# Splitting the last expert gather around the second block's attention, and moving part of the dense expert up-projections ahead of the dense loop

A Trainium2 kernel in Tile, reviewed for correctness before it was run.

## The reference

~~~python
import jax, jax.numpy as jnp
from jax import lax
import numpy as np
D_MODEL = 1024
BATCH = 1
SEQ = 512
DEPTH = 1
MIX_WIDTH = D_MODEL
RET_HEADS = 4
RET_DK = MIX_WIDTH // (2 * RET_HEADS)
RET_DV = MIX_WIDTH // (2 * RET_HEADS)
RET_WIDTH = RET_HEADS * RET_DV
RET_CHUNK = 128
DIFF_HEADS = 4
DIFF_DQK = MIX_WIDTH // (4 * DIFF_HEADS)
DIFF_DV = 2 * DIFF_DQK
DIFF_WIDTH = DIFF_HEADS * DIFF_DV
Q_BLOCK = 128
IN_SPLITS = [RET_HEADS * RET_DK, RET_HEADS * RET_DK, RET_WIDTH, RET_WIDTH,
             DIFF_HEADS * 2 * DIFF_DQK, DIFF_HEADS * 2 * DIFF_DQK, DIFF_WIDTH]
IN_COLS = sum(IN_SPLITS)
IN_OFFSETS = [int(o) for o in np.cumsum(IN_SPLITS)[:-1]]
PEER_HEADS = 8
PEER_TOPK = 16
N_KEYS = 128
N_EXPERTS = N_KEYS * N_KEYS
PEER_DQ = 256
PEER_TOKEN_BLOCK = 128
RMS_EPS = 1e-6
NEG_INF = -1e30
def rmsnorm(x, g=None):
    xf = x.astype(jnp.float32)
    y = xf * lax.rsqrt(jnp.mean(xf * xf, axis=-1, keepdims=True) + RMS_EPS)
    if g is not None:
        y = y * g.astype(jnp.float32)
    return y.astype(x.dtype)
def lambda_init(layer_idx):
    return 0.8 - 0.6 * float(np.exp(-0.3 * layer_idx))
def retention(q, k, v):
    B, T, H, dk = q.shape
    dv = v.shape[-1]
    C = RET_CHUNK
    N = T // C
    log_gamma = jnp.log1p(-jnp.exp2(-5.0 - jnp.arange(H, dtype=jnp.float32)))
    def chunks(a):
        return a.astype(jnp.float32).reshape(B, N, C, H, a.shape[-1]).transpose(1, 0, 3, 2, 4)
    qc, kc, vc = chunks(q), chunks(k) * (dk ** -0.5), chunks(v)
    idx = jnp.arange(C, dtype=jnp.float32)
    rel = idx[:, None] - idx[None, :]
    intra = jnp.where(rel >= 0, jnp.exp(log_gamma[:, None, None] * jnp.maximum(rel, 0.0)), 0.0)
    cross = jnp.exp(log_gamma[:, None] * (idx + 1.0))
    kdec = jnp.exp(log_gamma[:, None] * (C - 1.0 - idx))
    cdec = jnp.exp(log_gamma * C)
    def step(S, inp):
        qi, ki, vi = inp
        o = jnp.einsum('bhij,bhjv->bhiv', jnp.einsum('bhid,bhjd->bhij', qi, ki) * intra[None], vi)
        o = o + jnp.einsum('bhid,bhdv->bhiv', qi, S) * cross[None, :, :, None]
        S = S * cdec[None, :, None, None] + jnp.einsum('bhjd,bhjv->bhdv', ki * kdec[None, :, :, None], vi)
        return S, o
    S0 = jnp.zeros((B, H, dk, dv), jnp.float32)
    _, o = lax.scan(step, S0, (qc, kc, vc))
    return o.transpose(1, 0, 3, 2, 4).reshape(B, T, H, dv)
def alibi_slopes(n_heads):
    return jnp.exp2(-8.0 * (jnp.arange(n_heads, dtype=jnp.float32) + 1.0) / n_heads)
def diff_attention(q, k, v, lam):
    B, T, H, _, d = q.shape
    dv = v.shape[-1]
    C = Q_BLOCK
    N = T // C
    qb = (q.astype(jnp.float32) * (d ** -0.5)).reshape(B, N, C, H, 2, d).transpose(1, 0, 3, 4, 2, 5)
    kt = k.astype(jnp.float32).transpose(0, 2, 3, 1, 4)
    vt = v.astype(jnp.float32).transpose(0, 2, 1, 3)
    slopes = alibi_slopes(H)
    kpos = jnp.arange(T)
    def block(args):
        qi, start = args
        qpos = start + jnp.arange(C)
        dist = (qpos[:, None] - kpos[None, :]).astype(jnp.float32)
        bias = jnp.where(dist >= 0, -slopes[:, None, None] * dist, NEG_INF)
        s = jnp.einsum('bhpid,bhpjd->bhpij', qi, kt) + bias[None, :, None]
        p = jax.nn.softmax(s, axis=-1)
        a = p[:, :, 0] - lam * p[:, :, 1]
        return jnp.einsum('bhij,bhjv->bhiv', a, vt)
    o = lax.map(block, (qb, jnp.arange(N) * C))
    return o.transpose(1, 0, 3, 2, 4).reshape(B, T, H, dv)
def peer(xn, wq, subkeys, u, v):
    B, T, D = xn.shape
    xt = xn.reshape(-1, PEER_TOKEN_BLOCK, D)
    K = PEER_TOPK
    def block(xb):
        t = xb.shape[0]
        q = (xb @ wq).reshape(t, PEER_HEADS, 2, PEER_DQ // 2)
        s = jnp.einsum('thpd,hpkd->thpk', q, subkeys).astype(jnp.float32)
        s_top, i_top = lax.top_k(s, K)
        cand = (s_top[:, :, 0, :, None] + s_top[:, :, 1, None, :]).reshape(t, PEER_HEADS, K * K)
        c_top, c_idx = lax.top_k(cand, K)
        i1 = jnp.take_along_axis(i_top[:, :, 0], c_idx // K, axis=-1)
        i2 = jnp.take_along_axis(i_top[:, :, 1], c_idx % K, axis=-1)
        e = i1 * N_KEYS + i2
        g = jax.nn.softmax(c_top, axis=-1)
        ue = jnp.take(u, e, axis=0)
        ve = jnp.take(v, e, axis=0)
        act = jax.nn.gelu(jnp.einsum('thkd,td->thk', ue, xb).astype(jnp.float32), approximate=False)
        return jnp.einsum('thk,thkd->td', (g * act).astype(xb.dtype), ve)
    return lax.map(block, xt).reshape(B, T, D)
def first_inputs(seed: int = 0) -> dict:
    key = jax.random.key(seed)
    ks = jax.random.split(key, 13)
    f = jnp.float32
    x = jax.random.normal(ks[0], (BATCH, SEQ, D_MODEL), f)
    norm_mix_g = 1.0 + 0.02 * jax.random.normal(ks[1], (DEPTH, D_MODEL), f)
    w_in = jax.random.normal(ks[2], (DEPTH, D_MODEL, IN_COLS), f) * D_MODEL ** -0.5
    diff_lambda = 0.1 * jax.random.normal(ks[3], (DEPTH, 4, DIFF_DQK), f)
    diff_subln_g = 1.0 + 0.02 * jax.random.normal(ks[4], (DEPTH, DIFF_DV), f)
    w_out = jax.random.normal(ks[5], (DEPTH, MIX_WIDTH, D_MODEL), f) * MIX_WIDTH ** -0.5
    norm_ffn_g = 1.0 + 0.02 * jax.random.normal(ks[6], (DEPTH, D_MODEL), f)
    peer_wq = jax.random.normal(ks[7], (DEPTH, D_MODEL, PEER_HEADS * PEER_DQ), f) * D_MODEL ** -0.5
    peer_subkeys = jax.random.normal(ks[8], (DEPTH, PEER_HEADS, 2, N_KEYS, PEER_DQ // 2), f) * (PEER_DQ // 2) ** -0.5
    peer_u = jax.random.normal(ks[9], (DEPTH, N_EXPERTS, D_MODEL), f) * D_MODEL ** -0.5
    peer_v = jax.random.normal(ks[10], (DEPTH, N_EXPERTS, D_MODEL), f) * PEER_TOPK ** -0.5
    final_norm_g = 1.0 + 0.02 * jax.random.normal(ks[11], (D_MODEL,), f)
    return {"x": x, "norm_mix_g": norm_mix_g, "w_in": w_in, "diff_lambda": diff_lambda,
            "diff_subln_g": diff_subln_g, "w_out": w_out, "norm_ffn_g": norm_ffn_g,
            "peer_wq": peer_wq, "peer_subkeys": peer_subkeys, "peer_u": peer_u,
            "peer_v": peer_v, "final_norm_g": final_norm_g}
def first_block(x, norm_mix_g, w_in, diff_lambda, diff_subln_g, w_out, norm_ffn_g,
              peer_wq, peer_subkeys, peer_u, peer_v, final_norm_g):
    B, T, D = x.shape
    for l in range(DEPTH):
        h = rmsnorm(x, norm_mix_g[l])
        proj = h @ w_in[l]
        rq, rk, rv, rg, dq, dk, dv = jnp.split(proj, IN_OFFSETS, axis=-1)
        ry = retention(rq.reshape(B, T, RET_HEADS, RET_DK), rk.reshape(B, T, RET_HEADS, RET_DK),
                       rv.reshape(B, T, RET_HEADS, RET_DV))
        ry = rmsnorm(ry).reshape(B, T, RET_WIDTH)
        ret_out = (jax.nn.silu(rg.astype(jnp.float32)) * ry).astype(x.dtype)
        li = lambda_init(l)
        lp = diff_lambda[l].astype(jnp.float32)
        lam = jnp.exp(jnp.sum(lp[0] * lp[1])) - jnp.exp(jnp.sum(lp[2] * lp[3])) + li
        dy = diff_attention(dq.reshape(B, T, DIFF_HEADS, 2, DIFF_DQK), dk.reshape(B, T, DIFF_HEADS, 2, DIFF_DQK),
                            dv.reshape(B, T, DIFF_HEADS, DIFF_DV), lam)
        diff_out = (rmsnorm(dy, diff_subln_g[l]) * (1.0 - li)).reshape(B, T, DIFF_WIDTH).astype(x.dtype)
        x = x + jnp.concatenate([ret_out, diff_out], axis=-1) @ w_out[l]
        x = x + peer(rmsnorm(x, norm_ffn_g[l]), peer_wq[l], peer_subkeys[l], peer_u[l], peer_v[l])
    return rmsnorm(x, final_norm_g)
CHUNK = 64
EPS = 1e-6
N_HEADS_A = 8
N_KV_A = 2
HEAD_DIM = 64
ROT_DIM = HEAD_DIM // 4
ROPE_THETA = 500000.0
N_IDX_HEADS = 8
IDX_DIM = 32
IDX_ROT_DIM = IDX_DIM // 4
TOPK_MAX = 256
WIDTH_A = N_HEADS_A * HEAD_DIM
POOL_WINDOWS = (2, 4, 8, 16)
N_POOL_GROUPS = 4
POOL_GROUP_DIM = 128
WIDTH_B = N_POOL_GROUPS * POOL_GROUP_DIM
N_BRANCHES = 2
SPLIT_SIZES = (
    WIDTH_A,
    N_KV_A * HEAD_DIM,
    N_KV_A * HEAD_DIM,
    N_IDX_HEADS * IDX_DIM,
    IDX_DIM,
    N_IDX_HEADS,
    WIDTH_A,
    WIDTH_B,
    WIDTH_B,
    N_BRANCHES * D_MODEL,
)
D_IN = int(sum(SPLIT_SIZES))
SPLIT_POINTS = [int(s) for s in np.cumsum(SPLIT_SIZES)[:-1]]
def rms_norm(t, g):
    tf = t.astype(jnp.float32)
    tf = tf * lax.rsqrt(jnp.mean(tf * tf, axis=-1, keepdims=True) + EPS)
    return (tf * g.astype(jnp.float32)).astype(t.dtype)
def rope_tables(positions, rot_dim):
    half = rot_dim // 2
    inv_freq = ROPE_THETA ** (-jnp.arange(half, dtype=jnp.float32) / half)
    ang = positions.astype(jnp.float32)[..., None] * inv_freq
    return jnp.cos(ang), jnp.sin(ang)
def apply_partial_rope(t, cos, sin):
    half = cos.shape[-1]
    tf = t.astype(jnp.float32)
    c = cos[:, :, None, :]
    s = sin[:, :, None, :]
    t1 = tf[..., :half]
    t2 = tf[..., half:2 * half]
    out = jnp.concatenate([t1 * c - t2 * s, t1 * s + t2 * c, tf[..., 2 * half:]], axis=-1)
    return out.astype(t.dtype)
def dsa_attention(q, k, v, qi, ki, wi, k_sel):
    B, S = q.shape[0], q.shape[1]
    n_blocks = S // Q_BLOCK
    rep = N_HEADS_A // N_KV_A
    key_chunk = jnp.arange(S) // CHUNK
    scale = HEAD_DIM ** -0.5
    def block(i):
        start = i * Q_BLOCK
        qb = lax.dynamic_slice_in_dim(q, start, Q_BLOCK, axis=1)
        qib = lax.dynamic_slice_in_dim(qi, start, Q_BLOCK, axis=1)
        wib = lax.dynamic_slice_in_dim(wi, start, Q_BLOCK, axis=1)
        q_chunk = (start + jnp.arange(Q_BLOCK)) // CHUNK
        allowed = key_chunk[None, :] <= q_chunk[:, None]
        logits = jnp.einsum('bqhd,bsd->bqhs', qib, ki)
        iscore = jnp.einsum('bqhs,bqh->bqs', jax.nn.relu(logits), wib).astype(jnp.float32)
        iscore = jnp.where(allowed[None], iscore, -jnp.inf)
        _, idx = lax.top_k(iscore, k_sel)
        valid = key_chunk[idx] <= q_chunk[None, :, None]
        kg = jax.vmap(lambda kb, ib: kb[ib])(k, idx)
        vg = jax.vmap(lambda vb, ib: vb[ib])(v, idx)
        qg = qb.reshape(B, Q_BLOCK, N_KV_A, rep, HEAD_DIM)
        s = jnp.einsum('bqgrd,bqkgd->bqgrk', qg, kg).astype(jnp.float32) * scale
        s = jnp.where(valid[:, :, None, None, :], s, -jnp.inf)
        p = jax.nn.softmax(s, axis=-1).astype(v.dtype)
        o = jnp.einsum('bqgrk,bqkgd->bqgrd', p, vg)
        return o.reshape(B, Q_BLOCK, N_HEADS_A * HEAD_DIM)
    out = lax.map(block, jnp.arange(n_blocks))
    return out.transpose(1, 0, 2, 3).reshape(B, S, N_HEADS_A * HEAD_DIM)
def multiscale_pool(u, pool_w, pool_scale):
    B, S = u.shape[0], u.shape[1]
    ug = u.astype(jnp.float32).reshape(B, S, N_POOL_GROUPS, POOL_GROUP_DIM)
    cs = jnp.cumsum(ug, axis=1)
    t = jnp.arange(S)
    outs = []
    for g, w in enumerate(POOL_WINDOWS):
        c = cs[:, :, g]
        lagged = jnp.pad(c, ((0, 0), (w, 0), (0, 0)))[:, :S]
        count = jnp.minimum(t + 1, w).astype(jnp.float32)[None, :, None]
        outs.append((c - lagged) / count - ug[:, :, g])
    pooled = jnp.stack(outs, axis=2).astype(u.dtype)
    mixed = jnp.einsum('bsgc,gcd->bsgd', pooled, pool_w)
    return mixed.reshape(B, S, WIDTH_B) * pool_scale
def second_inputs(seed: int = 0) -> dict:
    key = jax.random.key(seed)
    ks = jax.random.split(key, 13)
    f32 = jnp.float32
    x = jax.random.normal(ks[0], (BATCH, SEQ, D_MODEL), f32)
    offsets = jax.random.randint(ks[1], (BATCH, 1), 0, 100000, dtype=jnp.int32)
    positions = (jnp.arange(SEQ, dtype=jnp.int32)[None, :] + offsets).astype(jnp.int32)
    norm_g = 1.0 + 0.02 * jax.random.normal(ks[2], (DEPTH, D_MODEL), f32)
    w_in = jax.random.normal(ks[3], (DEPTH, D_MODEL, D_IN), f32) * D_MODEL ** -0.5
    merge_bias = 0.02 * jax.random.normal(ks[4], (DEPTH, N_BRANCHES, D_MODEL), f32)
    q_norm_g = 1.0 + 0.02 * jax.random.normal(ks[5], (DEPTH, HEAD_DIM), f32)
    k_norm_g = 1.0 + 0.02 * jax.random.normal(ks[6], (DEPTH, HEAD_DIM), f32)
    pool_w = jax.random.normal(ks[7], (DEPTH, N_POOL_GROUPS, POOL_GROUP_DIM, POOL_GROUP_DIM), f32) * POOL_GROUP_DIM ** -0.5
    pool_scale = 1.0 + 0.1 * jax.random.normal(ks[8], (DEPTH, WIDTH_B), f32)
    w_branch_a = jax.random.normal(ks[9], (DEPTH, WIDTH_A, D_MODEL), f32) * WIDTH_A ** -0.5
    w_branch_b = jax.random.normal(ks[10], (DEPTH, WIDTH_B, D_MODEL), f32) * WIDTH_B ** -0.5
    w_out = jax.random.normal(ks[11], (DEPTH, D_MODEL, D_MODEL), f32) * D_MODEL ** -0.5
    return {"x": x, "positions": positions, "norm_g": norm_g, "w_in": w_in,
            "merge_bias": merge_bias, "q_norm_g": q_norm_g, "k_norm_g": k_norm_g,
            "pool_w": pool_w, "pool_scale": pool_scale, "w_branch_a": w_branch_a,
            "w_branch_b": w_branch_b, "w_out": w_out}
def second_block(x, positions, norm_g, w_in, merge_bias, q_norm_g, k_norm_g, pool_w, pool_scale,
              w_branch_a, w_branch_b, w_out):
    B, S = x.shape[0], x.shape[1]
    k_sel = min(TOPK_MAX, S // 4)
    cos_a, sin_a = rope_tables(positions, ROT_DIM)
    cos_i, sin_i = rope_tables(positions, IDX_ROT_DIM)
    for layer in range(DEPTH):
        h = rms_norm(x, norm_g[layer])
        proj = h @ w_in[layer]
        q, k, v, qi, ki, wi, z_a, u_b, z_b, gates = jnp.split(proj, SPLIT_POINTS, axis=-1)
        q = q.reshape(B, S, N_HEADS_A, HEAD_DIM)
        k = k.reshape(B, S, N_KV_A, HEAD_DIM)
        v = v.reshape(B, S, N_KV_A, HEAD_DIM)
        q = apply_partial_rope(rms_norm(q, q_norm_g[layer]), cos_a, sin_a)
        k = apply_partial_rope(rms_norm(k, k_norm_g[layer]), cos_a, sin_a)
        qi = apply_partial_rope(qi.reshape(B, S, N_IDX_HEADS, IDX_DIM), cos_i, sin_i) * (IDX_DIM ** -0.5)
        ki = apply_partial_rope(ki[:, :, None, :], cos_i, sin_i)[:, :, 0, :]
        wi = wi * (N_IDX_HEADS ** -0.5)
        a = dsa_attention(q, k, v, qi, ki, wi, k_sel) * jax.nn.silu(z_a)
        b = multiscale_pool(u_b, pool_w[layer], pool_scale[layer]) * jax.nn.silu(z_b)
        g = jax.nn.sigmoid(gates.reshape(B, S, N_BRANCHES, D_MODEL) + merge_bias[layer])
        y = g[:, :, 0] * (a @ w_branch_a[layer]) + g[:, :, 1] * (b @ w_branch_b[layer])
        x = x + y @ w_out[layer]
    return x
def setup_inputs(seed=0):
    out = dict(first_inputs(seed))
    for name, value in second_inputs(seed + 1).items():
        if name != "x":
            out[name + "_2"] = value
    return out
def reference(
    x, norm_mix_g, w_in, diff_lambda, diff_subln_g, w_out, norm_ffn_g, peer_wq, peer_subkeys,
    peer_u, peer_v, final_norm_g, positions_2, norm_g_2, w_in_2, merge_bias_2, q_norm_g_2,
    k_norm_g_2, pool_w_2, pool_scale_2, w_branch_a_2, w_branch_b_2, w_out_2,
):
    x = first_block(
        x, norm_mix_g, w_in, diff_lambda, diff_subln_g, w_out, norm_ffn_g, peer_wq,
        peer_subkeys, peer_u, peer_v, final_norm_g,
    )
    return second_block(
        x, positions_2, norm_g_2, w_in_2, merge_bias_2, q_norm_g_2, k_norm_g_2, pool_w_2,
        pool_scale_2, w_branch_a_2, w_branch_b_2, w_out_2,
    )
_drawn_inputs = setup_inputs
def setup_inputs(seed=0):
    import zlib
    import numpy as np
    out = dict(_drawn_inputs(seed))
    spreads = {}
    factors = {'diff_lambda': 6.481,
     'diff_subln_g': 3.642,
     'norm_ffn_g': 3.312,
     'norm_g_2': 5.734,
     'merge_bias_2': 8.0,
     'q_norm_g_2': 8.0,
     'k_norm_g_2': 8.0}
    for name, (base, spread) in spreads.items():
        noise = np.random.default_rng([zlib.crc32(name.encode()), seed]).standard_normal(out[name].shape)
        drawn = base * np.exp(spread * noise) if base else spread * noise
        out[name] = __import__('jax').numpy.asarray(drawn.astype(out[name].dtype))
    for name, factor in factors.items():
        out[name] = (out[name] * factor).astype(out[name].dtype)
    return out
~~~

## The kernel before

This version passed the check below.

Parts that the change does not touch are left out, as marked.

~~~python
from contextlib import ExitStack
import numpy as np
import concourse.bass as bass
import concourse.tile as tile
from concourse import mybir
F32 = mybir.dt.float32
F32R = mybir.dt.float32r
BF16 = mybir.dt.bfloat16
F16 = mybir.dt.float16
I32 = mybir.dt.int32
U32 = mybir.dt.uint32
AF = mybir.ActivationFunctionType
OP = mybir.AluOpType
AX = mybir.AxisListType
P = 128
D = 1024
T = 512
NT = T // P
EPS = 1e-6
NEG = -1e30
GONE = -3e38
TWO_PI = 2.0 * np.pi
LI = 0.8 - 0.6 * float(np.exp(-0.0))
def shape_constants():
# ... lines 25 to 36 left out
    parts["row"] = np.tile(np.arange(float(P)), (P, 1))
    half = r // 64
    parts["blk"] = np.where(half[None, :] <= half[:, None], 0.0, NEG)
    parts["iota"] = np.tile(np.arange(16.0), (P, 1))
    fa = np.float32(500000.0) ** (-np.arange(8, dtype=np.float32) / np.float32(8))
    fi = np.float32(500000.0) ** (-np.arange(4, dtype=np.float32) / np.float32(4))
    parts["freq"] = np.tile(np.concatenate([fa, fi]).astype(np.float32), (P, 1))
    cnt = np.stack([1.0 / np.minimum(np.arange(16) + 1, w) for w in (2, 4, 8, 16)])
    parts["icnt"] = np.tile(cnt.reshape(1, -1), (P, 1))
    at, out = {}, []
    n = 0
    for k, v in parts.items():
# ... lines 49 to 51 left out
        out.append(v)
    return np.ascontiguousarray(np.concatenate(out, axis=1)), at
def bcast_rows(ap, n):
    return bass.AP(tensor=ap.tensor, offset=ap.offset, ap=[[0, P], [1, n]])
class Net:
    def __init__(self, tc, ctx, a, const_at, dbg=None):
# ... lines 58 to 61 left out
        pool = lambda name, bufs=1, **k: ctx.enter_context(tc.tile_pool(name=name, bufs=bufs, **k))
# ... lines 63 to 68 left out
        self.xd = [self.dram.tile([P, D], F32, name=f"xd{t}") for t in range(NT)]
        self.xnd = {t: self.dram.tile([P, D], F32, name=f"xnd{t}") for t in GATHER}
        self.half = self.keep.tile([P, 16], F32, name="half")
        nc.gpsimd.memset(self.half, -0.5)
        self.picks, self.act = {}, {}
        self.turn = 0
        self.whole = True
        self.last = None
    def behind(self):
        return self.tc.issue_after(self.last.ins) if self.last else ExitStack()
    def load(self, pool, ts, src):
        for t in ts:
            xt = pool.tile([P, D], F32, name=f"x{t % 3}")
            self.nc.sync.dma_start(xt, src(t))
            self.xs[t] = xt
    def const(self, pool, name, **k):
        o, n = self.const_at[name]
        t = pool.tile([P, n], F32, name="c_" + name, **k)
        self.nc.sync.dma_start(t, self.a["consts"][:, o:o + n])
        return t
    def row(self, pool, ap, n, name, **k):
        t = pool.tile([P, n], F32, name=name, **k)
        self.nc.sync.dma_start(t, bcast_rows(ap, n))
        return t
    def show(self, name, ap, idx=None):
        if name in self.dbg:
            o = self.a["dbg_" + name]
            self.nc.sync.dma_start(o if idx is None else o[idx], ap)
    def acc(self):
        return self.ps.tile([P, 512], F32, name="acc", bufs=4)
    def sc(self):
        return self.ps.tile([P, 512], F32, name="sc", bufs=2)
    def sa(self, i):
        return self.acc() if i % 2 else self.sc()
    def tr(self):
        return self.ps.tile([P, 4, P], F32, name="tr", bufs=2)
# ... lines 105 to 107 left out
    def rstd(self, ss, n, width):
        nc = self.nc
        ms = self.wk.tile([P, 16], F32, name="ms", bufs=3)
        nc.vector.tensor_scalar(ms[:, :n], ss, 1.0 / width, EPS, op0=OP.mult, op1=OP.add)
        r = self.wk.tile([P, 16], F32, name="rstd", bufs=3)
        self.root = nc.gpsimd.tensor_tensor(r[:, :n], ms[:, :n], self.half[:, :n], OP.pow)
        return r
    def norm(self, out, x, g, scratch=None):
        nc = self.nc
        ss = self.wk.tile([P, 1], F32, name="ss", bufs=3)
        nc.scalar.activation(out if scratch is None else scratch, x, AF.Square, accum_out=ss)
        r = self.rstd(ss, 1, D)
        nc.vector.scalar_tensor_tensor(out, x, r[:, :1], g, op0=OP.mult, op1=OP.mult)
    def tsplit(self, hl, src, k0, i, bank=None, whole=None):
        nc = self.nc
        for j in range(0, src.shape[1] // P, 4):
# ... lines 124 to 127 left out
            if len(hl) == 1:
                nc.scalar.activation(hl[0][at], p, AF.Copy)
            else:
                self.split(hl[0][at], hl[1][at], p)
            if whole is not None:
                nc.scalar.activation(whole[:, j:j + 4, :], p, AF.Copy)
    def pair(self, n):
        if n == 1 and self.whole:
            if self.lone:
                return self.tp.tile([P, 8, P], F32, name="Tone"),
            return self.tp.tile([P, 8, P], F32, name="Thi", padded_shape=[P, 8, self.tpn * P]),
        hi = self.tp.tile([P, 8, n * P], F32R, name="Thi", padded_shape=[P, 8, self.tpn * P])
        lo = self.tp.tile([P, 8, n * P], F32R, name="Tlo", padded_shape=[P, 8, self.tpn * P])
        return hi, lo
    def weights(self, w, c0, n, nk, whole=False):
        nc = self.nc
        v = lambda b: b[:, :2 * n].rearrange("p (a n) -> p a n", a=2)
        for kk in range(0, nk, 2):
            self.turn += 1
            if whole and self.turn % 3:
                raw = v(self.ws.tile([P, D], F32R, name=("whi", "wlo")[self.turn % 3 - 1], bufs=3)).bitcast(F32)
            else:
                raw = v(self.ws.tile([P, D], F32, name="raw", bufs=self.nraw))
            self.loaded = nc.sync.dma_start(raw, w[kk * P:(kk + 2) * P, c0:c0 + n].rearrange("(a p) n -> p a n", p=P))
            parts = [raw]
            if not whole:
                parts = [v(self.ws.tile([P, D], F32R, name=x, bufs=3)) for x in ("whi", "wlo")]
                self.split(*parts, raw, nc.gpsimd if self.turn % self.lo_of[1] < self.lo_of[0] else None)
            for i in range(2):
                yield kk + i, [x[:, i, :] for x in parts]
    @staticmethod
    def passes(x, w):
        if len(x) == 1:
            return [(x[0], w[0])]
        return [(x[0], w[0]), (x[0], w[1]), (x[1], w[0])]
    def proj(self, hl, w, c0, n, nk, ntile, evac, k0=0):
        ps = [self.acc() for _ in range(ntile)]
        for k, parts in self.weights(w, c0, n, nk, len(hl) == 1):
            for i in range(ntile):
                ws = self.passes([x[:, k0 + k, i * P:(i + 1) * P] for x in hl], parts)
                for q, (x, y) in enumerate(ws):
                    self.nc.tensor.matmul(ps[i][:, :n], x, y, start=k == 0 and q == 0,
                                          stop=k == nk - 1 and q == len(ws) - 1)
        for i in range(ntile):
            evac(i, ps[i][:, :n])
    def projT(self, hl, w, c0, ntile, dst, scales, pool):
        nc = self.nc
        ncol = ntile * P
        if ntile == 1 and len(hl) == 2:
            def evac(i, p):
                t = pool.tile([P, 512], F32, name="once", bufs=OB, padded_shape=[P, 640])
# ... lines 179 to 182 left out
                if len(set(scales)) == 1:
                    nc.scalar.activation(dst, q, AF.Copy, scale=scales[0])
                else:
                    for c in range(4):
                        nc.scalar.activation(dst[:, c, :], q[:, c, :], AF.Copy, scale=scales[c])
            self.proj(hl, w, c0, 512, 8, 1, evac)
            return
        ps = [self.acc() for _ in range(4)]
        for k, parts in self.weights(w, c0, 512, 8, len(hl) == 1):
            for c in range(4):
                ws = self.passes([x[:, c * P:(c + 1) * P] for x in parts], [x[:, k, :] for x in hl])
                for q, (x, y) in enumerate(ws):
                    nc.tensor.matmul(ps[c][:, :ncol], x, y, start=k == 0 and q == 0, stop=k == 7 and q == len(ws) - 1)
        for c in range(4):
            nc.scalar.activation(dst[:, c, :], ps[c][:, :ncol], AF.Copy, scale=scales[c])
    def mixer_setup(self, pool):
        nc, a = self.nc, self.a
        self.b1 = pool
        self.rkT = pool.tile([P, 4, T], F32, name="rkT")
        self.dkT = pool.tile([P, 4, T], F32, name="dkT")
        self.rv = pool.tile([P, NT, 512], F32, name="rv")
        self.dv = pool.tile([P, NT, 512], F32, name="dv")
# ... lines 205 to 207 left out
        lam = pool.tile([P, 4], F32, name="lam")
        with self.tc.tile_pool(name="lp", bufs=1) as lpp:
            lp = self.row(lpp, a["diff_lambda"], 256, "lp")
            scr = lpp.tile([P, 64], F32, name="scr")
# ... lines 212 to 222 left out
    def mixer(self, ts):
# ... lines 224 to 233 left out
        for i, t in enumerate(ts):
            h = self.hn.tile([P, D], F32, name="h")
# ... lines 236 to 239 left out
        with tc.tile_pool(name="mq", bufs=1) as mq, tc.tile_pool(name="mw", bufs=2) as mw:
            dqT = mq.tile([P, 4, n * P], F32, name="dqT")
            mix = mq.tile([P, n, D], F32, name="mixed")
            def put(dst, i0=0, f=AF.Copy):
                return lambda i, p: nc.scalar.activation(dst[:, i0 + i, :], p, f)
            if t0:
                self.lo_of = LO2F
            self.projT(hl, w, 2560, n, self.dkT[:, :, cols], [1.0] * 4, self.hn)
            self.lead = self.loaded
            if t0 and LO2N == 1:
                self.lo_of = LO2
            self.proj(hl, w, 3072, 512, 8, n, put(self.dv, t0))
            if t0 and LO2N == 2:
                self.lo_of = LO2
            self.projT(hl, w, 2048, n, dqT, [64 ** -0.5 / s for s in slopes], mw)
            if MARK == 1: self.last = self.last or self.loaded
            soft, heads = {}, {}
            def front(i, t, h):
                w_ = (t + 1) * P
                pe = []
                sm = mw.tile([P, 2], F32, name="sm", bufs=DEEP + 2)
# ... lines 261 to 265 left out
                r = mw.tile([P, 3], F32, name="rc", bufs=DEEP + 2)
# ... lines 267 to 270 left out
            def back(i, t, h):
                if h == 0:
                    heads[0] = mw.tile([P, 512], F32, name="heads", bufs=1)
# ... lines 274 to 284 left out
            qT = mq.tile([P, 4, n * P], F32, name="rqT")
            sg = mq.tile([P, n, 512], F32, name="sg")
# ... lines 287 to 294 left out
            for i, t in enumerate(ts):
# ... lines 296 to 298 left out
                for h in range(4):
# ... lines 300 to 303 left out
                    pt = mw.tile([P, w_], F32, name="PT", padded_shape=[P, T])
# ... lines 305 to 318 left out
    def expo(self, pool, s, bias, n, sm, name, scale=1.0, bufs=2):
        nc = self.nc
        e = pool.tile([P, n], F32, name=name, padded_shape=[P, T], bufs=bufs)
        mx = pool.tile([P, 1], F32, name="mx", bufs=4)
        nc.vector.tensor_tensor_reduce(e, s, bias, -scale, -GONE, OP.add, OP.min, accum_out=mx)
        nc.scalar.activation(e, e, AF.Exp, bias=mx, scale=-1.0, accum_out=sm)
        return e
    def transposed(self, pool, src, n):
        nc = self.nc
# ... lines 328 to 330 left out
        t = pool.tile([P, n, P], F32, name="aT", padded_shape=[P, 4, P])
        nc.scalar.activation(t, p[:, :n, :], AF.Copy)
        return t
    def headnorm(self, o, scale, dst):
        nc = self.nc
        ss = self.wk.tile([P, 4], F32, name="hss", bufs=3)
        for h in range(4):
            s = slice(h * P, (h + 1) * P)
            nc.scalar.activation(dst[:, s], o[:, s], AF.Square, accum_out=ss[:, h:h + 1])
        r = self.rstd(ss, 4, P)
        for h in range(4):
            s = slice(h * P, (h + 1) * P)
            nc.vector.scalar_tensor_tensor(dst[:, s], o[:, s], r[:, h:h + 1], scale(h), op0=OP.mult, op1=OP.mult)
    def top16(self, lists):
        nc = self.nc
# ... lines 346 to 353 left out
    def select_setup(self, pool):
        nc = self.nc
        iota = self.const(pool, "iota")
        self.iota = self.keep.tile([P, 16], BF16, name="iotab")
        nc.vector.tensor_copy(self.iota, iota)
        self.skT = pool.tile([P, 16, P], F32, name="skT")
        for j in range(0, 16, 4):
            sk = self.skT[:, j:j + 4, :]
            with self.tc.issue_after(self.lead.ins):
                nc.sync.dma_start(sk, self.a["peer_subkeys"][0, j // 2:j // 2 + 2].rearrange("h p k d -> k (h p) d"))
            p = self.tr()
# ... lines 365 to 367 left out
    def scores(self, ts, sp, sw):
# ... lines 369 to 373 left out
        for i, t in enumerate(ts):
            xn = sw.tile([P, D], F32, name="xnt")
            self.norm(xn, self.xs[t], g)
            o = DENSE.index(t) * P if t in DENSE else None
            self.tsplit(hl, xn, 0, i, whole=None if o is None else self.xw[:, :, o:o + P])
            if t in GATHER:
                nc.sync.dma_start(self.xnd[t], xn)
            nc.sync.dma_start(self.xd[t], self.xs[t])
        self.normed = self.root.ins
        for t in ts:
            st = sp.tile([P, 16, P], F32, name=f"s{t}", bufs=1)
            self.s[t] = st
        for b in range(4):
            qT = sw.tile([P, 4, n * P], F32, name="pqT")
            self.projT(hl, a["peer_wq"][0], b * 512, n, qT, [1.0] * 4, sw)
            for i, t in enumerate(ts):
# ... lines 390 to 393 left out
                nc.scalar.activation(self.s[t][:, 4 * b:4 * b + 4, :].rearrange("p a b -> p (a b)"), p, AF.Copy)
        return hl
    def select(self, t, sw, idx, parts=1):
        nc = self.nc
        n = 8 // parts
        flat = lambda x: x.rearrange("p a b -> p (a b)")
        dense = t not in GATHER
        eng = [nc.gpsimd if t and c in SPOOL else nc.vector for c in "abcdefgh"]
        if not dense:
            ei, gws = self.picks[t]
            self.ei[t], self.gw[t] = ei, flat(gws)
        for part in range(parts):
            h0 = part * n
            full, f3 = [P, n, 16, 16], [P, n, 16]
            v = sw.tile([P, n, 2, 16], F32, name="v")
            ix = sw.tile([P, n, 2, 16], U32, name="ix")
            self.top16([(v[:, h, q, :], ix[:, h, q, :], self.s[t][:, 2 * (h0 + h) + q, :])
                        for h in range(n) for q in range(2)])
            cand = sw.tile([P, n, 136], F32, name="cand", bufs=1)
# ... lines 413 to 417 left out
            cv = sw.tile(f3, F32, name="cv")
            ci = sw.tile(f3, U32, name="ci")
            self.top16([(cv[:, h, :], ci[:, h, :], cand[:, h]) for h in range(n)])
            ixb = sw.tile([P, n, 2, 16], BF16, name="ixb", bufs=1)
            eng[2].tensor_copy(ixb, ix)
            cu = sw.tile([P, 3, n, 16], U32, name="cu", bufs=1)
# ... lines 424 to 426 left out
            cf = sw.tile([P, 3, n, 16], F32, name="cf", bufs=1)
            nc.vector.tensor_copy(cf, cu)
            ab = sw.tile([P, 2, n, 16], BF16, name="ab", bufs=1)
            d = sw.tile(f3, F32, name="d", bufs=1)
# ... lines 431 to 434 left out
            fnd = sw.tile([P, 3, n, 16], F32, name="fnd", bufs=2)
            for q in range(2):
                oh = sw.tile(full, BF16, name="oh", bufs=1)
# ... lines 438 to 442 left out
                nc.vector.tensor_tensor(fnd[:, q], oh[:, :, :, 0], oh[:, :, :, 1], OP.add)
            gw = fnd[:, 2] if dense else gws[:, h0:h0 + n]
            sm = sw.tile([P, n], F32, name="gsm")
            eng[7].tensor_tensor(gw, cv, cv[:, :, 0:1].to_broadcast(f3), OP.subtract)
# ... lines 447 to 453 left out
        if dense:
            self.show("gw", flat(gw), slice(t * P, (t + 1) * P))
            p = self.wide()
            for j in range(3):
                self.picked = nc.tensor.transpose(p[:, j, :], flat(fnd[:, j]), self.ident).ins
            o = DENSE.index(t) * P
            nc.scalar.activation(idx[:, 0:2, o:o + P], p[:, 0:2, :], AF.Copy)
            nc.scalar.activation(self.gk[:, o:o + P], p[:, 2, :], AF.Copy)
    def room(self, t, pool):
        self.picks[t] = pool.tile([P, P], I32, name=f"ei{t}"), pool.tile([P, 8, 16], F32, name=f"gw{t}")
        self.act[t] = pool.tile([P, P], F32, name=f"act{t}")
    def gather(self, t, hold):
        nc, a = self.nc, self.a
        ei, gw = self.ei[t], self.gw[t]
        act = self.act[t]
        pause = self.normed if t == 0 else None
        xn = self.ga.tile([P, D], F32, name="gx", bufs=1)
        nc.sync.dma_start(xn, self.xnd[t])
        for k in range(P):
            r = self.fetch(a["peer_u"][0], ei, k, self.mark if k >= hold else pause if k >= PAUSE else None)
            nc.vector.scalar_tensor_tensor(r, r, 1.0, xn, op0=OP.mult, op1=OP.mult, accum_out=act[:, k:k + 1])
        nc.scalar.activation(act, act, AF.Gelu)
        nc.vector.tensor_tensor(act, act, gw, OP.mult)
        x = self.ga.tile([P, D], F32, name="gx", bufs=1)
        nc.sync.dma_start(x, self.xd[t])
        for k in range(P):
            r = self.fetch(a["peer_v"][0], ei, k, self.mark if P + k >= hold else pause)
            nc.vector.scalar_tensor_tensor(x, r, act[:, k:k + 1], x, op0=OP.mult, op1=OP.add)
        if t == GATHER[-1]:
            self.xs = {t: x}
        else:
            nc.sync.dma_start(self.xd[t], x)
    def fetch(self, src, ei, k, hold):
        r = self.ga.tile([P, D], F32, name="rows", bufs=ROWS)
        with self.tc.issue_after(hold) if hold else ExitStack():
            self.nc.gpsimd.indirect_dma_start(out=r, out_offset=None, in_=src,
                                              in_offset=bass.IndirectOffsetOnAxis(ap=ei[:, k:k + 1], axis=0))
        return r
    def spread(self, idx, sa, sb, gb):
        nc = self.nc
        full = [P, P, 4]
        cr = gb.tile([P, 4, P], F32, name="A", bufs=AB)[:, 0, :]
        o, _ = self.const_at["row"]
        nc.sync.dma_start(cr, self.a["consts"][:, o:o + P])
        row4 = gb.tile(full, F16, name="row4", bufs=1)
        nc.scalar.activation(row4, cr[:, :, None].to_broadcast(full), AF.Copy)
        for t in range(0, sa.shape[2], 4):
            p = self.acc()
            E1 = gb.tile(full, F16, name="E1", bufs=AB)
            E2 = gb.tile([P, 4, P], F32, name="E2", bufs=AB)
            A = gb.tile([P, 4, P], F32, name="A", bufs=AB)
# ... lines 505 to 512 left out
            d = sa[:, :, t:t + 4]
            nc.vector.tensor_tensor(d, g[:, 0:EARLY, :], d, OP.mult)
            if t % 16:
                nc.vector.tensor_copy(sb[:, :, t:t + 4], g[:, EARLY:, :])
            else:
                nc.scalar.activation(sb[:, :, t:t + 4], g[:, EARLY:, :], AF.Copy)
            if t == HOLD:
                self.sb_last = sb[:, 0, t:t + 1]
                self.hold(gb)
    def wide(self):
        return self.ps.tile([P, 4, P], F32, name="acc", bufs=4)
    def up(self, e, hl, nt, dst, pool, half, bank=None):
        nc = self.nc
        u = self.st.tile([P, D], F32, name="raw", bufs=RAW)
        nc.sync.dma_start(u, self.a["peer_u"][0, e * P:(e + 1) * P, :])
        h = self.sc()
        for f in range(2):
            uT = [pool.tile([P, 4, P], x.dtype, name="uT", bufs=half) for x in hl]
            self.tsplit(uT, u[:, f * 512:(f + 1) * 512], 0, 0, bank)
            for k in range(4):
                ps = self.passes([x[:, k, :] for x in uT], [x[:, 4 * f + k, 0:nt] for x in hl])
                for q, (x, y) in enumerate(ps):
                    nc.tensor.matmul(h[:, :nt], x, y, start=f == k == q == 0, stop=f == 1 and k == 3 and q == len(ps) - 1)
        nc.scalar.activation(dst, h[:, :nt], AF.Gelu)
    def hold(self, gb):
        t = gb.tile([P, 1], F32, name="held")
        self.mark = self.nc.gpsimd.tensor_copy(t, self.sb_last).ins
    def early(self, e, hl, nt, wp, bufs, pool, half):
        w = wp.tile([P, nt], F32, name="w", bufs=bufs)
        self.up(e, hl, nt, w, pool, half)
        return w
    def dense(self, ts, hl, sa, sb, dn, ue):
        nc, a = self.nc, self.a
        n = len(ts)
        nt = n * P
        mm = nc.tensor.matmul
        slot = lambda e: sa[:, e, :] if e < EARLY else sb[:, e - EARLY, :]
        V = {}
        def vp(e):
            V[e] = dn.tile([P, D], F32, name="v", bufs=VB)
            nc.sync.dma_start(V[e], a["peer_v"][0, e * P:(e + 1) * P, :])
        def op(e):
            v, w = [V.pop(e)], [slot(e)]
            if e % MIX[1] < MIX[0]:
                for x in (v, w):
                    hl_ = [dn.tile(list(x[0].shape), F32R, name=f"h{x[0].shape[1]}", bufs=1),
                           dn.tile(list(x[0].shape), F32R, name=f"l{x[0].shape[1]}", bufs=1)]
                    self.split(*hl_, x[0])
                    x[:] = hl_
            for i in range(n):
                for c in range(2):
                    ps = self.passes([x[:, i * P:(i + 1) * P] for x in w], [x[:, c * 512:(c + 1) * 512] for x in v])
                    for q, (x, y) in enumerate(ps):
                        mm(o[i][c], x, y, start=e == q == 0, stop=e == P - 1 and q == len(ps) - 1)
        o = [[self.acc() for _ in range(2)] for _ in range(n)]
        for e in range(VB - 1):
            vp(e)
        done = first = EARLY + WX
        for e in range(P):
            if e + VB - 1 < P:
                vp(e + VB - 1)
            op(e)
            while done < P and done - first < (e + 1) * (P - first) / LASTUP:
                nc.vector.tensor_tensor(slot(done), slot(done), self.early(done, hl, nt, dn, 1, ue, HALFE), OP.mult)
                done += 1
        self.sums = dict(zip(ts, o))
    def after(self, t):
        nc = self.nc
        if t in self.xs:
            x = self.xs[t]
        else:
            x = self.hn.tile([P, D], F32, name="x2")
            nc.sync.dma_start(x, self.xd[t])
        for c, o in enumerate(self.sums.pop(t, ())):
            h = x[:, c * 512:(c + 1) * 512]
            nc.vector.tensor_tensor(h, o, h, OP.add)
        self.show("x2", x, slice(t * P, (t + 1) * P))
        return x
    def rope_tables(self, pool, keep):
        nc, a = self.nc, self.a
        pi = pool.tile([P, NT], I32, name="pi")
        nc.sync.dma_start(pi, a["positions_2"][0].rearrange("(n p) -> p n", p=P))
        freq = self.const(pool, "freq")
        pf = pool.tile([P, NT], F32, name="pf")
        nc.vector.tensor_copy(pf, pi)
        full = [P, NT, 12]
        ang = pool.tile(full, F32, name="ang")
        nc.vector.tensor_tensor(ang, pf[:, :, None].to_broadcast(full), freq[:, None, :].to_broadcast(full), OP.mult)
        k = pool.tile(full, F32, name="kk")
# ... lines 602 to 610 left out
        sin = keep.tile(full, F32, name="sin")
        cos = keep.tile(full, F32, name="cos")
# ... lines 613 to 620 left out
    def rope(self, pool, x, n, half, cos, sin):
        nc = self.nc
        f = [P, n, half]
        t1, t2 = x[:, :, 0:half], x[:, :, half:2 * half]
        c, s = cos[:, None, :].to_broadcast(f), sin[:, None, :].to_broadcast(f)
        w = pool.tile([P, 4, n, half], F32, name=f"rope{half}", bufs=1)
# ... lines 627 to 632 left out
    def second_setup(self, pool):
        nc, a = self.nc, self.a
        self.gains = [self.row(self.hn, a[x], D, x, bufs=1) for x in ("final_norm_g", "norm_g_2")]
        self.psc = self.row(pool, a["pool_scale_2"], 512, "psc")
        gqk = pool.tile([P, 2, 64], F32, name="gqk")
        nc.sync.dma_start(gqk[:, 0], bcast_rows(a["q_norm_g_2"], 64))
# ... lines 639 to 643 left out
        self.pw = pool.tile([P, 4, P], F32, name="pw")
        nc.sync.dma_start(self.pw, a["pool_w_2"][0].rearrange("g c d -> c g d"))
        self.kT = pool.tile([P, T], F32, name="kT2")
        self.kiT = pool.tile([P, T], F32, name="kiT")
        self.vn = pool.tile([P, NT, P], F32, name="vn")
        self.tail = pool.tile([P, 4, 16], F32, name="tail")
        nc.gpsimd.memset(self.tail, 0.0)
    def second(self, ts, bp, bw):
        nc, a = self.nc, self.a
# ... lines 653 to 658 left out
        G = bp.tile([P, n, 2 * D], F32, name="G", padded_shape=[P, GN, 2 * D])
        for i, t in enumerate(ts):
            x = self.after(t)
            h = G[:, i, 0:D] if i else self.hn.tile([P, D], F32, name="h2", bufs=1)
# ... lines 663 to 668 left out
        qk = bp.tile([P, n, 640], F32, name="qk", padded_shape=[P, GN, 640])
        qi = bp.tile([P, n, 296], F32, name="qi", padded_shape=[P, GN, 296])
        za = bp.tile([P, n, 512], F32, name="za", padded_shape=[P, GN, 512])
        zb = bp.tile([P, n, 512], F32, name="zb", padded_shape=[P, GN, 512])
        uT = bp.tile([P, 4, wide], F32, name="uT", padded_shape=[P, 4, 16 + GN * P])
# ... lines 674 to 683 left out
        qT = bp.tile([P, 4, ncol], F32, name="qT2", padded_shape=[P, 4, GN * P])
        qiT = bp.tile([P, 2, ncol], F32, name="qiT", padded_shape=[P, 2, GN * P])
        for i, t in enumerate(ts):
# ... lines 687 to 689 left out
            kr = bw.tile([P, 4, 32], F32, name="kr", bufs=1)
            nc.gpsimd.tensor_copy(kr, y[:, 8:9, :].to_broadcast([P, 4, 32]))
            p = self.tr()
            for c in range(2):
# ... lines 694 to 699 left out
        for i, t in enumerate(ts):
            x = qk[:, i, :].rearrange("p (h d) -> p h d", d=64)
            sq = bw.tile([P, 10, 64], F32, name="once", bufs=OB)
            nc.vector.tensor_tensor(sq, x, x, OP.mult)
            ss = bw.tile([P, 10], F32, name="qss")
            nc.vector.tensor_reduce(ss, sq, AX.X, OP.add)
            r = self.rstd(ss, 10, 64)
            nc.vector.tensor_tensor(x, x, r[:, :10, None].to_broadcast([P, 10, 64]), OP.mult)
            nc.vector.tensor_tensor(x[:, 0:8], x[:, 0:8], self.gqk[:, 0, None, :].to_broadcast([P, 8, 64]), OP.mult)
            nc.vector.tensor_tensor(x[:, 8:10], x[:, 8:10], self.gqk[:, 1, None, :].to_broadcast([P, 2, 64]), OP.mult)
            self.rope(bw, x, 10, 8, self.cos[:, t, 0:8], self.sin[:, t, 0:8])
            xr = bw.tile([P, 4, 2, 64], F32, name="once", bufs=OB, padded_shape=[P, 5, 2, 64])
            nc.gpsimd.tensor_copy(xr, x[:, 0:8].rearrange("p (g c) d -> p c g d", g=2))
            p = self.tr()
            for c in range(4):
                nc.tensor.transpose(p[:, c, :], xr[:, c].rearrange("p g d -> p (g d)"), self.ident)
            nc.scalar.activation(qT[:, :, i * P:(i + 1) * P], p, AF.Copy)
            p = self.tr()
            nc.tensor.transpose(p[:, 0, :], qk[:, i, 512:640], self.ident)
            nc.scalar.activation(self.kT[:, t * P:(t + 1) * P], p[:, 0, :], AF.Copy)
        def put_za(i, p):
            nc.scalar.activation(za[:, i, :], p, AF.Silu)
        def put_zb(i, p):
            nc.scalar.activation(zb[:, i, :], p, AF.Silu)
            nc.gpsimd.tensor_tensor(zb[:, i, :], zb[:, i, :], self.psc, OP.mult)
        self.proj(hl, w, 1064, 512, 8, n, put_za)
        nc.vector.tensor_copy(uT[:, :, 0:16], self.tail)
        self.projT(hl, w, 1576, n, uT[:, :, 16:], [1.0] * 4, bw)
        nc.vector.tensor_copy(self.tail, uT[:, :, ncol:])
        self.proj(hl, w, 2088, 512, 8, n, put_zb)
        av = qk[:, :, 0:512]
        self.attend(ts, qT, bm, av, bw)
        for b in range(4):
            mb = self.row(bw, a["merge_bias_2"][0, b // 2, (b % 2) * 512:], 512, "once", bufs=OB, padded_shape=[P, 640])
            def put_g(i, p):
                d = G[:, i, b * 512:(b + 1) * 512]
                nc.vector.tensor_tensor(d, p, mb, OP.add)
                nc.scalar.activation(d, d, AF.Sigmoid)
            self.proj(hl, w, 2600 + b * 512, 512, 8, n, put_g)
        hl = self.pair(n)
        pl = self.pooled(uT, t0, ncol, bw)
        for i, t in enumerate(ts):
            p = self.acc()
            for c in range(4):
                nc.tensor.matmul(p[:, c * P:(c + 1) * P], pl[:, c, i * P:(i + 1) * P], self.pw[:, c, :], start=True, stop=True)
            bv = bw.tile([P, 512], F32, name="once", bufs=OB, padded_shape=[P, 640])
            nc.vector.tensor_tensor(bv, p, zb[:, i, :], OP.mult)
            self.show("b2", bv, slice(t * P, (t + 1) * P))
            self.tsplit(hl, bv, 4, i, self.wide)
        for c in (0, 512):
            def put_b(i, p):
                d = G[:, i, D + c:D + c + 512]
                nc.vector.tensor_tensor(d, p, d, OP.mult)
            self.proj(hl, a["w_branch_b_2"][0], c, 512, 4, n, put_b, k0=4)
# ... lines 754 to 766 left out
        for c in (0, 512):
            def put_o(i, p):
                o = bw.tile([P, 512], F32, name="once", bufs=OB, padded_shape=[P, 640])
# ... lines 770 to 780 left out
    def index(self, ts, qiT, qi, pool):
        nc = self.nc
        sel = {}
        for i, t in enumerate(ts):
# ... lines 785 to 788 left out
            isc = pool.tile([P, n], F32, name="isc", padded_shape=[P, T])
            for h in range(8):
# ... lines 791 to 793 left out
                rl = pool.tile([P, n], F32, name="rl", padded_shape=[P, T])
                nc.scalar.activation(rl, s[:, :n], AF.Relu)
                if h == 0:
                    nc.vector.tensor_scalar(isc, rl, wi[:, 0:1], None, op0=OP.mult)
                else:
                    nc.vector.scalar_tensor_tensor(isc, rl, wi[:, h:h + 1], isc, op0=OP.mult, op1=OP.add)
            nc.vector.tensor_tensor(isc[:, n - P:n], isc[:, n - P:n], self.blk, OP.add)
            sel[t] = isc
        for _ in range(16):
            for isc in sel.values():
                m8 = pool.tile([P, 8], F32, name="m8", bufs=4)
                nc.vector.max(m8, isc)
                nc.vector.match_replace(isc, m8, isc, GONE)
        for isc in sel.values():
            nc.vector.tensor_scalar(isc, isc, GONE / 2, NEG, op0=OP.is_gt, op1=OP.mult)
        return {**sel, 0: self.blk}
    def attend(self, ts, qT, bm, av, pool):
        nc = self.nc
        sums, soft = {}, {}
        def front(i, t, h):
            n = (t + 1) * P
            if h == 0:
                sums[i] = pool.tile([P, 8], F32, name="asm")
# ... lines 817 to 830 left out
    def pooled(self, uT, t0, ncol, pool):
        nc = self.nc
        wide = 16 + ncol
        for c in range(4):
            u = uT[:, c, :]
            w = 2 << c
            cur, lead = u, 0
            for step in range(c + 1):
                sh = 1 << step
                nx = pool.tile([P, wide], F32, name="psum_", padded_shape=[P, 16 + GN * P])
                lead += sh
                nc.vector.tensor_tensor(nx[:, lead:], cur[:, lead:], cur[:, lead - sh:wide - sh], OP.add)
                cur = nx
            if t0 == 0:
                f = pool.tile([P, 16], F32, name="pfirst")
                nc.vector.tensor_tensor(f, cur[:, 16:32], self.icnt[:, c * 16:(c + 1) * 16], OP.mult)
                nc.vector.tensor_tensor(f, f, u[:, 16:32], OP.subtract)
            nc.vector.scalar_tensor_tensor(u[:, 16:], cur[:, 16:], 1.0 / w, u[:, 16:], op0=OP.mult, op1=OP.subtract)
            if t0 == 0:
                nc.vector.tensor_copy(u[:, 16:32], f)
        return uT[:, :, 16:]
ROWS = 4
RAW = 3
HALFE = 4
WX = 9
DEEP = 1
PEB = 2
P0B = 2
VB = 2
EARLY = 37
MIX = (1, 2)
LASTUP = 124
LO1 = (0, 1)
LO2 = (0, 1)
LO2F = (1, 2)
LO2N = 3
LO3 = (1, 1)
HOLD = 252
HOLDS = [168, 0]
AB = 3
DENSE = [1, 2]
GATHER = [0, 3]
WHOLE = True
OB = 2
SPOOL = "d"
WHOLE0 = True
PAUSE = 128
SP0 = 2
SP3 = 1
MARK = 4
GROUPS = [[0, 1, 2], [3]]
GN = max(len(g) for g in GROUPS)
def build(tc, a, const_at, dbg=None):
    with ExitStack() as ctx:
        n = Net(tc, ctx, a, const_at, dbg)
        pool = lambda name, bufs=1, **k: tc.tile_pool(name=name, bufs=bufs, **k)
        n.ga = ctx.enter_context(pool("ga", 2, side="right"))
        n.room(0, ctx.enter_context(pool("g0", side="right")))
        first(n, pool, ctx)
        n.tpn, n.nraw, n.whole, n.lone, n.lo_of = GN, 3, WHOLE, False, LO3
        with pool("tp2") as n.tp, pool("hn2", 2) as n.hn, pool("ws2") as n.ws, pool("b2") as b2, \
                pool("bp") as bp, pool("bw", 2) as bw:
            for t, hold in zip(GATHER, HOLDS):
                n.gather(t, hold)
            n.second_setup(b2)
            for ts in GROUPS:
                n.second(ts, bp, bw)
def first(n, pool, ctx):
    n.tpn, n.nraw = 3, 4
    n.whole, n.lone = WHOLE0, True
    nd = len(DENSE) * P
    with ExitStack() as right:
        with pool("xe") as n.xe, pool("tp1") as n.tp, pool("ws1") as n.ws, pool("sk") as sk:
            with pool("b1") as b1, pool("hn") as n.hn:
                n.mixer_setup(b1)
                n.lo_of = LO1
                n.mixer([0])
                n.select_setup(sk)
                with pool("sp") as sp, pool("se", 2) as se:
                    with pool("sw", 2) as sw:
                        n.scores([0], sp, sw)
                    n.select(0, se, None, SP0)
                n.lo_of = LO2
                n.mixer([1, 2, 3])
            g3 = ctx.enter_context(pool("g3", side="right"))
# ... lines 916 to 919 left out
            idx = ix.tile([P, 2, nd], F16, name="idx")
            n.gk = ix.tile([P, nd], F32, name="gk")
            n.xw = ix.tile([P, 8, nd], F32, name="xw")
            keys = ExitStack()
            late = keys.enter_context(pool("late", side="right"))
            se = keys.enter_context(pool("se", side="right"))
            with pool("sw", 2) as sw:
                n.scores([1, 2, 3], late, sw)
            with pool("rt") as rt:
                n.rope_tables(rt, g3)
        with pool("ue") as ue, pool("sa") as sap:
            sa = sap.tile([P, EARLY, nd], F32, name="sa")
            for e in range(EARLY):
                n.up(e, [n.xw], nd, sa[:, e, :], ue, HALFE, n.wide if e % 2 else None)
            for t in DENSE + [3]:
                n.select(t, se, idx, SP3 if t == 3 else 1)
            keys.close()
            with pool("sb") as sbp:
                sb = sbp.tile([P, P - EARLY, nd], F32, name="sb")
                with pool("gb", 2) as gb:
                    with n.tc.issue_after(n.picked):
                        ahead = [n.early(EARLY + i, [n.xw], nd, gb, WX, ue, HALFE) for i in range(WX)]
                    n.spread(idx, sa, sb, gb)
                    for i, w in enumerate(ahead):
                        n.nc.vector.tensor_tensor(sb[:, i, :], sb[:, i, :], w, OP.mult)
                with pool("dx") as dx:
                    dh = [dx.tile([P, 8, nd], F32R, name=f"dh{i}") for i in range(2)]
                    n.split(*dh, n.xw)
                    picks.close()
                    with pool("dn", 2) as dn:
                        n.dense(DENSE, dh, sa, sb, dn, ue)
_INS = ["x", "norm_mix_g", "w_in", "diff_lambda", "diff_subln_g", "w_out", "norm_ffn_g", "peer_wq", "peer_subkeys",
        "peer_u", "peer_v", "final_norm_g", "positions_2", "norm_g_2", "w_in_2", "merge_bias_2", "q_norm_g_2",
        "k_norm_g_2", "pool_w_2", "pool_scale_2", "w_branch_a_2", "w_branch_b_2", "w_out_2"]
def kernel(**inputs):
    import concourse.bacc as _bacc
    from concourse.bass_utils import run_bass_kernel_spmd as _run
    nc = _bacc.Bacc("TRN2", target_bir_lowering=False, num_devices=1)
    consts, const_at = shape_constants()
    arrays, a = {}, {}
    for name in _INS:
        v = np.ascontiguousarray(inputs[name])
        arrays["in_" + name] = v
        a[name] = nc.dram_tensor("in_" + name, v.shape, mybir.dt.from_np(v.dtype), kind="ExternalInput").ap()
    arrays["consts"] = consts
    a["consts"] = nc.dram_tensor("consts", consts.shape, F32, kind="ExternalInput").ap()
    a["out"] = nc.dram_tensor("out", (1, T, D), F32, kind="ExternalOutput").ap()
    with tile.TileContext(nc, schedule_with_timeline_sim=True) as tc:
        build(tc, a, const_at)
    r = _run(nc, [arrays], core_ids=[0])
    return r.results[0]["out"]
~~~

## The change

The row gather for the last token tile becomes a generator. It issues the first 56 `peer_v` rows, pauses, and resumes after the first group's attention in the second block, so that the remaining 72 fetches and their vector work fill a later gap. The resumed fetches are queued on GpSimd behind the `psc` scaling of `zb`. In addition, two expert up-projections (`LINK`) run between `spread` and the dense loop, with Gelu written in place in PSUM and multiplied straight into `sb`, so that the dense loop starts with fewer left to do.

~~~diff
--- before.py
+++ after.py
@@ -476,8 +476,11 @@
         nc.vector.tensor_tensor(act, act, gw, OP.mult)
         x = self.ga.tile([P, D], F32, name="gx", bufs=1)
         nc.sync.dma_start(x, self.xd[t])
         for k in range(P):
+            if t == GATHER[-1] and k == REST:
+                yield
+                hold, self.mark = 0, self.scaled
             r = self.fetch(a["peer_v"][0], ei, k, self.mark if P + k >= hold else pause)
             nc.vector.scalar_tensor_tensor(x, r, act[:, k:k + 1], x, op0=OP.mult, op1=OP.add)
         if t == GATHER[-1]:
             self.xs = {t: x}
@@ -532,12 +535,17 @@
             for k in range(4):
                 ps = self.passes([x[:, k, :] for x in uT], [x[:, 4 * f + k, 0:nt] for x in hl])
                 for q, (x, y) in enumerate(ps):
                     nc.tensor.matmul(h[:, :nt], x, y, start=f == k == q == 0, stop=f == 1 and k == 3 and q == len(ps) - 1)
-        nc.scalar.activation(dst, h[:, :nt], AF.Gelu)
+        h = h[:, :nt]
+        nc.scalar.activation(h if dst is None else dst, h, AF.Gelu)
+        return h
     def hold(self, gb):
         t = gb.tile([P, 1], F32, name="held")
         self.mark = self.nc.gpsimd.tensor_copy(t, self.sb_last).ins
+    def link(self, e, hl, nt, dst, pool, half):
+        h = self.up(e, hl, nt, None, pool, half)
+        self.nc.vector.tensor_tensor(dst, dst, h, OP.mult)
     def early(self, e, hl, nt, wp, bufs, pool, half):
         w = wp.tile([P, nt], F32, name="w", bufs=bufs)
         self.up(e, hl, nt, w, pool, half)
         return w
@@ -566,9 +574,9 @@
                         mm(o[i][c], x, y, start=e == q == 0, stop=e == P - 1 and q == len(ps) - 1)
         o = [[self.acc() for _ in range(2)] for _ in range(n)]
         for e in range(VB - 1):
             vp(e)
-        done = first = EARLY + WX
+        done = first = EARLY + WX + LINK
         for e in range(P):
             if e + VB - 1 < P:
                 vp(e + VB - 1)
             op(e)
@@ -720,16 +728,17 @@
         def put_za(i, p):
             nc.scalar.activation(za[:, i, :], p, AF.Silu)
         def put_zb(i, p):
             nc.scalar.activation(zb[:, i, :], p, AF.Silu)
-            nc.gpsimd.tensor_tensor(zb[:, i, :], zb[:, i, :], self.psc, OP.mult)
+            self.scaled = nc.gpsimd.tensor_tensor(zb[:, i, :], zb[:, i, :], self.psc, OP.mult).ins
         self.proj(hl, w, 1064, 512, 8, n, put_za)
         nc.vector.tensor_copy(uT[:, :, 0:16], self.tail)
         self.projT(hl, w, 1576, n, uT[:, :, 16:], [1.0] * 4, bw)
         nc.vector.tensor_copy(self.tail, uT[:, :, ncol:])
         self.proj(hl, w, 2088, 512, 8, n, put_zb)
         av = qk[:, :, 0:512]
         self.attend(ts, qT, bm, av, bw)
+        next(self.rest, None)
         for b in range(4):
             mb = self.row(bw, a["merge_bias_2"][0, b // 2, (b % 2) * 512:], 512, "once", bufs=OB, padded_shape=[P, 640])
             def put_g(i, p):
                 d = G[:, i, b * 512:(b + 1) * 512]
@@ -852,8 +861,10 @@
 ROWS = 4
 RAW = 3
 HALFE = 4
 WX = 9
+LINK = 2
+REST = 56
 DEEP = 1
 PEB = 2
 P0B = 2
 VB = 2
@@ -890,9 +901,10 @@
         n.tpn, n.nraw, n.whole, n.lone, n.lo_of = GN, 3, WHOLE, False, LO3
         with pool("tp2") as n.tp, pool("hn2", 2) as n.hn, pool("ws2") as n.ws, pool("b2") as b2, \
                 pool("bp") as bp, pool("bw", 2) as bw:
             for t, hold in zip(GATHER, HOLDS):
-                n.gather(t, hold)
+                n.rest = n.gather(t, hold)
+                next(n.rest, None)
             n.second_setup(b2)
             for ts in GROUPS:
                 n.second(ts, bp, bw)
 def first(n, pool, ctx):
@@ -941,8 +953,10 @@
                         ahead = [n.early(EARLY + i, [n.xw], nd, gb, WX, ue, HALFE) for i in range(WX)]
                     n.spread(idx, sa, sb, gb)
                     for i, w in enumerate(ahead):
                         n.nc.vector.tensor_tensor(sb[:, i, :], sb[:, i, :], w, OP.mult)
+                for e in range(EARLY + WX, EARLY + WX + LINK):
+                    n.link(e, [n.xw], nd, sb[:, e - EARLY, :], ue, HALFE)
                 with pool("dx") as dx:
                     dh = [dx.tile([P, 8, nd], F32R, name=f"dh{i}") for i in range(2)]
                     n.split(*dh, n.xw)
                     picks.close()
~~~

## The check

The check is the build for the chip, then a run in the instruction-level simulator with its race detector on. The run must end, and the outputs must be finite and agree with the reference within bounds. The ways it can end:

A. it passes
B. a data race: two accesses to the same memory (SBUF, PSUM or DRAM) that nothing orders, a PSUM bank conflict among them
C. a semaphore race: a wait that different increments can meet, or an increment or clear that is not ordered with a wait and can change what the wait sees
D. deadlock or hang: instructions wait on each other for ever, whether the build finds the cycle, the simulator stops, or the run times out
E. NaN or inf turns up in an output or on the way
F. wrong values: finite, but they differ from the reference by more than the check allows
G. a read of memory that was never written or still holds another tile's data, or an access out of bounds
H. the build refuses the kernel: no space, an operand or instruction that the hardware rules do not allow, or a check of the builder such as low-precision accumulation
I. the chip stops the program with an error

## The review, before the run

**`link` and `up`.** With `dst` None, ScalarE applies Gelu in place on the `sc` bank and VectorE then multiplies `sb` by it. The output is fp32. The multiply has one PSUM input and one SBUF input, within the one-PSUM-input limit the Trainium skill gives in "PSUM — Partial Sum Buffer". `sc` has two slots, and each is tracked until the multiply has read it. The next user opens with `start=True`. Safe.

**Expert coverage.** `early` covers 0..36 directly, `ahead` covers 37..45, `link` covers 46 and 47 (`sb` columns 9 and 10), and the dense loop starts at `EARLY + WX + LINK` = 48. Before `op(e)`, `done` is at least 48 + 80·e/124. That exceeds e for every trip and reaches 128 by e = 124. No expert is skipped or scaled twice.

**Generator control.** For t = 0 there is no yield, so `next(n.rest, None)` runs it to the end. For t = 3 it stops at k = 56. The first `second` call resumes it and the second call finds it exhausted, where the default absorbs the end.

**GpSimd order.** `self.scaled` is set by `put_zb` before the resume and is a GpSimd instruction, as are the fetches. `hold = 0` makes all 72 remaining fetches follow it. `x` keeps the single `gx` slot through the pause and no other code takes that tag. `act[3]` and `ei[3]` belong to `g3`, which stays open. Safe.

**Python state across the pause: `self.xs`.** This place deserves the least trust. The end of `gather` does `self.xs = {t: x}`. That line publishes tile 3, and it is also the only visible place that drops the old entries. `load` filled `self.xs[t]` for 0, 1, 2 and 3 during the mixers. `scores` reads them and copies them to `xd` without removing them.

Before the change, the assignment ran before `second([0, 1, 2])`. In `after`, `if t in self.xs` was therefore false for 0, 1 and 2, and `x` came from `self.xd[t]`.

Now the assignment runs only after the resume, which sits behind `self.attend(...)`. The loop `x = self.after(t)` runs much earlier in the same call. For t = 0, 1, 2 it finds the old mixer tiles.

- t = 0: `gather(0)` wrote its result to `xd[0]`, while `xs[0]` holds the value without the expert sum. Its tag is `x{t % 3}` = `x0`, the tag of tile 3, and the tiles appear to come from the one-buffer pool `xe`.
- t = 1, 2: `after` would add `self.sums` into tiles whose pool closed long before.

These tiles now have accessors near the end of the program, so their release moves there.

- The load of tile 3 needs the `x0` slot, so it waits for `xs[0]` to be read by the second block.
- That read writes `h2` in `hn2`, opened after `first` has closed its pools, over space that work downstream of tile 3 used.
- `mixer([1, 2, 3])` projects all three tiles together, so that work needs tile 3's load.
- Likewise `xs[1]` is held until the dense sums are added. The dense sums need `sa`, whose pool opens after `xe` closes and probably takes its space.

Each path closes a cycle, which slot allocation should find during the build. If the builder instead rejects a handle from a closed pool, the result is a refusal. If it releases at pool close, the read meets another tile's bytes. Even with intact bytes, tile 0 would lack its expert sum, so the values would be wrong. A pass needs the left-out lines to clear `xs`, and the reassignment form `{t: x}` suggests they do not.

**Other checks.** The `peer_v` accumulation order is unchanged, and the final `after(3)` sees the finished `x`.

Chances: A 6%, B 2%, C 1%, D 54%, E 2%, F 9%, G 10%, H 15%, I 1%.

Forecast: D.

## The result

The version deadlocked.

~~~text
DeadlockException: Deadlock detected!
Tile x0_1111 (needed by I-1112, InstDMACopy from kernel.py::82) is waiting for a slot of tag 'x0' (without tag= or offset=, a tile's tag is its name) of pool 'xe' (bufs=1); all of that tag's slots are held by x0_125.
Tile whi_1285 (needed by I-1287, InstActivation from kernel.py::106) is waiting for a slot of tag 'whi' (without tag= or offset=, a tile's tag is its name) of pool 'ws1' (bufs=3); all of that tag's slots are held by whi_1195, whi_1225, whi_1255.
Tile raw_1392 (needed by I-1393, InstDMACopy from kernel.py::151) is waiting for a slot of tag 'raw' (without tag= or offset=, a tile's tag is its name) of pool 'ws1' (bufs=4); all of that tag's slots are held by raw_1283, raw_1320, raw_1344, raw_1368.
If the tiles on a line above must be live at the same time, raise bufs= for their tag or give some of them another tag.
  line 981, in kernel: with tile.TileContext(nc, schedule_with_timeline_sim=True) as tc:
~~~

## The repair

A later version passed the same check. Against the failing version:

~~~diff
--- before.py
+++ after.py
@@ -472,18 +472,19 @@
         for k in range(P):
             r = self.fetch(a["peer_u"][0], ei, k, self.mark if k >= hold else pause if k >= PAUSE else None)
             nc.vector.scalar_tensor_tensor(r, r, 1.0, xn, op0=OP.mult, op1=OP.mult, accum_out=act[:, k:k + 1])
         nc.scalar.activation(act, act, AF.Gelu)
         nc.vector.tensor_tensor(act, act, gw, OP.mult)
         x = self.ga.tile([P, D], F32, name="gx", bufs=1)
         nc.sync.dma_start(x, self.xd[t])
         for k in range(P):
             if t == GATHER[-1] and k == REST:
+                self.xs = {}
                 yield
                 hold, self.mark = 0, self.scaled
             r = self.fetch(a["peer_v"][0], ei, k, self.mark if P + k >= hold else pause)
             nc.vector.scalar_tensor_tensor(x, r, act[:, k:k + 1], x, op0=OP.mult, op1=OP.add)
         if t == GATHER[-1]:
             self.xs = {t: x}
         else:
             nc.sync.dma_start(self.xd[t], x)
     def fetch(self, src, ei, k, hold):
~~~

## Why

**The fault.** The generator split moved a side effect. The end of `gather` for tile 3 runs `self.xs = {t: x}`. That line publishes the gathered tile 3, and it also drops the four tiles that the mixers left in `self.xs`.

Before the change it ran before any call of `second`. Now `if t == GATHER[-1] and k == REST:` yields first. The assignment now runs inside `next(self.rest, None)`, which stands behind `self.attend(...)` in `second`.

Earlier in that same call, `x = self.after(t)` tests `if t in self.xs`. For tiles 0, 1 and 2 the test is now true, so `after` returns or updates the mixer's tiles and does not read `self.xd[t]`.

**How the message comes about.** In `load`, the name is `f"x{t % 3}"`, so among tiles 0 to 3 only 0 and 3 share the tag `x0`. The message gives `bufs=1`. Line 82 counts out to the `dma_start` in `load`. In code order:

1. The holder, `x0_125`, is tile 0's `x`, loaded for `mixer([0])`.
2. The waiter, `x0_1111`, is tile 3's `x`, loaded for `mixer([1, 2, 3])`.
3. The new last reader of the holder is in `second([0, 1, 2])`, through `after(0)`.

A tile is released after all its accessors, so tile 3's load waits for a read far behind it in the code. For the reported deadlock, that read must in turn wait for work that needs tile 3, by a path that the message does not print; this closes the cycle. The other two lines fit as backlog:

- `projT` in `mixer([1, 2, 3])` multiplies against all three token tiles at once, so its matmuls cannot run without tile 3.
- The split weights then fill the three `whi` slots.
- Four `raw` tiles wait behind them. Line 151 is the weight DMA in `weights`.

**The repair.** Its only line is `self.xs = {}` before the `yield`. At the pause the mixer's tiles are forgotten, so `after` takes its `else` branch for 0, 1 and 2 and reads `xd`. The last readers of the `x0` tile are again in the first block. On resume, `self.xs = {t: x}` still hands the gathered tile 3 to the second group. Nothing printed reads `self.xs` between the pause and the resume except `after` on 0, 1 and 2.

This cures the fault. Tile 0's expert sum is written only to `xd[0]`, by `nc.sync.dma_start(self.xd[t], x)`, so the old `xs[0]` was stale as well as long-lived. Raising `bufs` for `x0`, as the message suggests, could at best remove the slot wait. Tile 0 would then lack its expert sum (not run).

`LINK`, `link`, the Gelu in place in PSUM, the value of `REST`, `self.scaled` and `hold = 0` are not the fault. The repair leaves them as they were, and that version passes.

**Not settled.** The message does not print the path from the late reader back to tile 3. As far as the printed lines show, `after(0)` and the norm behind it need no data from tile 3. The likely link is space: `h2` lives in `hn2`, opened after `first` closes its pools. Whether tiles 1 and 2 close a second cycle is not shown either; their tags `x1` and `x2` have no second user in `load`, and no line of the message names them.

## On a chip

No program reaches the chip, because the deadlock is found while slots are allocated in the build. If the same code were given enough slots (not run), a chip would also compute tile 0 without its expert sum, since `after(0)` would read the mixer's tile and not `xd[0]`; this rests on the code.

## The review in hindsight

The review was right in cause and letter. The deciding step was to treat `self.xs = {t: x}` as a deletion as well as a publication, and to place it against `x = self.after(t)`. From there, "These tiles now have accessors near the end of the program, so their release moves there" leads straight to the `x0` slot. The review named that slot together with holder and waiter, as the message does. It also pointed out from the code that tile 0 would miss its expert sum, which no run showed.

Two weaker points remain. The second path, through `xs[1]` and `sa`, is neither confirmed nor refuted by the message. "`early` covers 0..36 directly" names the wrong method: `first` calls `n.up` for those experts. The coverage count itself holds.

## What to carry to other kernels

When a function becomes a generator, or its tail is moved later, list every assignment to shared Python state in that tail and find the readers that now run before it. An assignment that replaces a dictionary also removes entries, and a membership test on that dictionary may depend on the removal. A stale tile handle read late extends the tile's life to that read, so a later tile of the same tag with `bufs=1` can wait for ever. Before raising `bufs` as a deadlock message offers, check whether the late reader was meant to touch the old tile at all.
